# A change to a kernel

A Trainium2 kernel in raw Bass. Each change is traced through the code before it is run; then its result is given, and at the end why.

## The inputs

From the reference program:

~~~python
D_MODEL = 1024
BATCH = 1
SEQ = 256
DEPTH = 2
HEAD_DIM = 64
GROUP_WIDTH = D_MODEL // 2
GROUP_HEADS = GROUP_WIDTH // HEAD_DIM
RW_HEADS = GROUP_HEADS
RW_DIM = GROUP_WIDTH
DECAY_LORA = 64
AAA_LORA = 64
GATE_LORA = 128
RW_GN_EPS = 64e-5
MLA_HEADS = GROUP_HEADS
MLA_NOPE = HEAD_DIM
MLA_ROPE = HEAD_DIM // 2
MLA_V = HEAD_DIM
MLA_Q_RANK = D_MODEL // 4
MLA_KV_RANK = D_MODEL // 8
FOX_HEADS = GROUP_HEADS
FOX_DIM = GROUP_WIDTH
MOBA_HEADS = GROUP_HEADS
MOBA_DIM = GROUP_WIDTH
MOBA_BLOCK = 256
MOBA_TOPK = 3
MOBA_Q_CHUNK = 32
Q_BLOCK = 128
ROPE_THETA = 10000.0
NORM_EPS = 1e-6
D_FF = 256 * ((8 * D_MODEL // 3 + 255) // 256)
N_EXPERTS = 8
TOP_K = 2
D_EXPERT = 7 * D_MODEL // 2
RW_SIZES = (RW_DIM, RW_DIM, RW_DIM, DECAY_LORA, AAA_LORA, GATE_LORA)
RW_COLS = sum(RW_SIZES)
MLA_SIZES = (MLA_Q_RANK, MLA_KV_RANK, MLA_ROPE)
IN0_COLS = RW_COLS + sum(MLA_SIZES)
FOX_SIZES = (FOX_DIM, FOX_DIM, FOX_DIM, FOX_HEADS)
FOX_COLS = sum(FOX_SIZES)
D_MIX = D_MODEL
def setup_inputs(seed=0):
    out = dict(first_inputs(seed))
    for name, value in second_inputs(seed + 1).items():
        if name != "x":
            out[name + "_2"] = value
    return out
def setup_inputs(seed=0):
    import zlib
    import numpy as np
    out = dict(_drawn_inputs(seed))
    spreads = {}
    factors = {'rw_lnx_b_0': 2.743,
     'mla_qnorm_0': 2.702,
     'norm_gain_2': 4.323,
     'conv_b_2': 3.519,
     'gate_a_b_2': 35.868,
     'gate_x_b_2': 26.529}
    for name, (base, spread) in spreads.items():
        noise = np.random.default_rng([zlib.crc32(name.encode()), seed]).standard_normal(out[name].shape)
        drawn = base * np.exp(spread * noise) if base else spread * noise
        out[name] = __import__('jax').numpy.asarray(drawn.astype(out[name].dtype))
    for name, factor in factors.items():
        out[name] = (out[name] * factor).astype(out[name].dtype)
    return out
~~~

## The kernel

This version passes the check below. Parts that the changes do not touch are left out, as marked.

~~~python
from contextlib import ExitStack
import numpy as np
import concourse.bass as bass
from concourse import mybir
F32 = mybir.dt.float32
F32R = mybir.dt.float32r
BF16 = mybir.dt.bfloat16
I32 = mybir.dt.int32
ALU = mybir.AluOpType
ACT = mybir.ActivationFunctionType
AX_X = mybir.AxisListType.X
P = 128
T = 256
TT = T // P
D = 1024
DC = D // P
# ... lines 17 to 19 left out
GC = GW // P
E = 8
RING = 5
DEEP = 7
SLOT = 2048
# ... lines 25 to 27 left out
MOE_STEPS = 14
MOE_SLOTS = 3 * MOE_STEPS
QN = 8 * MOE_STEPS
PAIRS = 3
N_EARLY = N_IN0 + N_OUT + N_FFN + N_IN1 + N_OUT
N_MOE = E * MOE_SLOTS
# ... lines 34 to 43 left out
def rope_table(n_rot, theta, period, first=0):
# ... lines 45 to 53 left out
def rope_partner(n_rot, period, first=0):
# ... lines 55 to 89 left out
    for name, rot, theta, period, first in (("mla", 32, 1e4, 128, 64), ("full", 64, 1e4, 64, 0), ("part", 16, 5e5, 64, 0)):
# ... lines 91 to 98 left out
def program(nc, x_dram, const_dram, param_dram, w_dram, out_dram, const_at):
    ctx = ExitStack()
    with ctx:
        def sb(name, cols, dt=F32):
            return ctx.enter_context(nc.sbuf_tensor(name, [P, cols], dt))
        def sem(name):
            return ctx.enter_context(nc.semaphore(name))
        with nc.sbuf_tensor("weight_ring", [P, DEEP * SLOT], F32) as ring:
            pass
        with ExitStack() as over:
            over.enter_context(nc.sbuf_tensor("ring_start", [P, 3 * SLOT], F32))
            scratch_b = over.enter_context(nc.sbuf_tensor("rwkv_scratch", [P, 7168], F32))
        with ExitStack() as over:
            pair_low = [over.enter_context(nc.sbuf_tensor(f"moe_pair_low{i}", [P, 2 * SLOT], F32R)) for i in range(PAIRS)]
            down_low = [over.enter_context(nc.sbuf_tensor("moe_down_low0", [P, SLOT], F32R))]
        split_ring = [sb(f"split_ring{i}", SLOT, F32R) for i in range(DEEP)]
        whi = split_ring[RING:]
# ... lines 116 to 118 left out
        with nc.sbuf_tensor("moe_down_high0", [P, SLOT], F32R) as down_high0:
            pass
        with nc.sbuf_tensor("late_y_low", [P, DC * T], F32R) as ylo_:
            pass
        yc_ = sb("ycat", DC * T)
# ... lines 124 to 126 left out
        with nc.sbuf_tensor("late_y_high", [P, DC * T], F32R) as yhi_:
# ... lines 128 to 134 left out
        with ExitStack() as over:
            over.enter_context(nc.sbuf_tensor("parameters_start", [P, par_at["wa2"][0]], F32))
            late_high = [over.enter_context(nc.sbuf_tensor(f"late_high{i}", [P, SLOT], F32R)) for i in range(2)]
        with ExitStack() as over:
            over.enter_context(nc.sbuf_tensor("parameters_first", [P, par_at["wa2"][0]], F32))
# ... lines 140 to 142 left out
        tiny = sb("tiny", 192)
# ... lines 144 to 146 left out
        with nc.sbuf_tensor("arena", [P, ARENA], F32) as arena:
            pass
        with ExitStack() as over:
            over.enter_context(nc.sbuf_tensor("arena_start", [P, ARENA - 4 * SLOT - 4 * 512 - T], F32))
            ohT = over.enter_context(nc.sbuf_tensor("onehot_turned", [P, T], F32R))
            hhi = [over.enter_context(nc.sbuf_tensor(f"hidden_high{i}", [P, 512], F32R)) for i in range(2)]
            hlo = [over.enter_context(nc.sbuf_tensor(f"hidden_low{i}", [P, 512], F32R)) for i in range(2)]
            pair_high0 = over.enter_context(nc.sbuf_tensor("moe_pair_high0", [P, 2 * SLOT], F32R))
            down_high1 = over.enter_context(nc.sbuf_tensor("moe_down_high1", [P, SLOT], F32R))
# ... lines 156 to 162 stand in the diff
        uhi = uhi_[:, :].rearrange("p (c t) -> p c t", c=DC)
        ulo = ulo_[:, :].rearrange("p (c t) -> p c t", c=DC)
        u_parts, y_parts = (uhi, ulo), [x[:, :].rearrange("p (c t) -> p c t", c=DC) for x in (yhi_, ylo_)]
        xhi, xlo = [[x[:, i * D:(i + 1) * D].rearrange("p (c s) -> p c s", c=DC) for i in range(2)] for x in (uhi_, ulo_)]
        ycat = yc_[:, :].rearrange("p (c t) -> p c t", c=DC)
# ... lines 168 to 174 left out
        def col(name, i):
            a, _ = par_at[name]
# ... lines 177 to 180 left out
            def take(self, n):
                a = self.at
                self.at += n
                assert self.at <= ARENA, self.at
                return arena[:, a:a + n]
        def chunks(ap, c):
            return ap.rearrange("p (c t) -> p c t", c=c)
        banks = [ctx.enter_context(nc.psum_tensor(f"bank{i}", [P, 512], F32)) for i in range(8)]
        loaded = sem("inputs_loaded")
        tables_loaded = sem("tables_loaded")
# ... lines 191 to 198 stand in the diff
        flag_ready = sem("expert_passes_known")
        names = ("squares_ready", "std_ready", "u_half", "u_ready", "h_ready", "y_ready",
                 "zero_ready",
# ... lines 202 to 206 left out
                 "fox_z", "fox_e", "fox_d", "stick_z", "stick_l", "stick_n", "stick_arg", "stick_w",
                 "conv_done", "lru_gates", "lru_a", "lru_t", "lru_q", "lru_s", "lam_in", "lam_e", "lam_c",
                 "gate_done", "y_piece",
                 "router_l", "router_e", "router_sel", "tok_major", "onehot", "moe_yhi", "moe_ohT",
                 "moe_tab", "moe_gu", "moe_sig", "moe_hid", "moe_down", "moe_x", "moe_y", "moe_ytok",
                 "moe_gt", "moe_gtt", "moe_g", "moe_sc", "moe_add", "moe_end",
                 "act_hi", "act_lo", "moe_xh", "moe_h", "moe_tr", "moe_hh", "ffn_h", "ffn_hh", "moe_act", "moe_vec", "ffn_gate", "ffn_gu", "ffn_sig", "ffn_hid", "ffn_down", "out_ready")
        S = {n: sem(n) for n in names}
        class Channel:
# ... lines 216 to 222 left out
            def fill(self, ins):
                ins.then_inc(self.filled, 1)
                self.np += 1
                return self.np
            def take(self, eng):
                eng.wait_ge(self.filled, self.nc + 1)
                return banks[self.which[self.nc % len(self.which)]]
            def free(self, ins):
                ins.then_inc(self.freed, 1)
                self.nc += 1
                return self.nc
        A = Channel((0, 1, 6, 7), sem("psum_for_scalar"), sem("scalar_read_psum"))
        V = Channel((2, 3, 4, 5), sem("psum_for_vector"), sem("vector_read_psum"))
        class Step:
            def __init__(self, eng, chain):
                self.eng, self.chain, self.n, self.said = eng, chain, 0, {}
            def own(self, ins):
                self.n += 1
                ins.then_inc(self.chain, 1)
                self.eng.wait_ge(self.chain, self.n)
            def lone(self, ins):
                self.n += 1
                ins.then_inc(self.chain, 1)
            def settle(self):
                self.eng.wait_ge(self.chain, self.n)
            def say(self, ins, name):
                self.said[name] = self.said.get(name, 0) + 1
                ins.then_inc(S[name], 1)
# ... lines 251 to 334 left out
        hq = chunks(ah.take(GC * T), GC)
        hk = chunks(ah.take(GC * T), GC)
        hv = ah.take(TT * GW).rearrange("p (a n) -> p a n", a=TT)
        gate = chunks(ah.take(DC * T), DC)
        cq, ck = [chunks(ah.take(2 * T), 2) for _ in range(2)]
        cv = ah.take(TT * T).rearrange("p (a n) -> p a n", a=TT)
        LRU = ah.at
        bx = chunks(ah.take(2 * T), 2)
# ... lines 343 to 345 left out
        zl, zb = [ah.take(4 * 384).rearrange("p (h n) -> p h n", h=4) for _ in range(2)]
        zw = zb
        LOGITS = ah.at
        late_Lg = [ah.take(384) for _ in range(NH)]
        late_PT = [arena[:, LRU + i * 384:LRU + (i + 1) * 384] for i in range(NH)]
        assert LRU + NH * 384 <= LRU + 10 * T + 4 * 384
        hra, hrb = arena[:, LOGITS:LOGITS + 2 * T], arena[:, LOGITS + 2 * T:LOGITS + 4 * T]
        assert a1.at <= ARENA - (NL + 4) * 384
        lam_t = tiny[:, 16:44]
        lam_s = tiny[:, 164:168]
        nmx = tiny[:, 80:96].rearrange("p (n k) -> p n k", k=2)
        zsum = tiny[:, 96:112].rearrange("p (n k) -> p n k", k=2)
        rz = tiny[:, 112:128].rearrange("p (n k) -> p n k", k=2)
        LATE_ORDER = (8, 10, 11, 0, 1, 2, 3, 12, 4, 5, 9, 13, 6, 7) + tuple(range(N_IN2, N_IN2 + N_OUT))
# ... lines 360 to 366 stand in the diff
        for q in range(QN):
# ... lines 368 to 387 stand in the diff
        @block.tensor
        def _(pe):
            wn = [0, 0]
# ... lines 391 to 398 left out
            def parts(n, late, inner):
                pair = (high_of[late][n % len(high_of[late])], split_ring[place(n, late)])
# ... lines 401 to 406 left out
            def operand_piece(c):
                if c in operand["first"]:
                    pe.wait_ge(S["act_lo"], operand["first"].pop(c))
            def project(ch, late=0, order=range(DC), x=u_parts):
                n = wn[late]
                pe.wait_ge(split[late], n + 1)
                h, l = parts(n, late, DC)
                bank = ch.claim(pe)[:, :].rearrange("p (j t) -> p j t", j=2)
                for j in range(2):
                    cols = slice(j * P, (j + 1) * P)
                    for i, c in enumerate(order):
                        operand_piece(c)
                        last = mm3(bank[:, j, :], (h[:, c, cols], l[:, c, cols]), (x[0][:, c, :], x[1][:, c, :]), i == 0, i == DC - 1)
                consumed[late, n] = (ch.filled, ch.fill(last))
                wn[late] += 1
            def project_tok(ch, late=0):
                n = wn[late]
                pe.wait_ge(split[late], n + 1)
                h, l = parts(n, late, DC)
                bank = ch.claim(pe)[:, :].rearrange("p (a n) -> p a n", a=TT)
                for a in range(TT):
                    rows = slice(a * P, (a + 1) * P)
                    for c in range(DC):
                        operand_piece(c)
                        last = mm3(bank[:, a, :], (uhi[:, c, rows], ulo[:, c, rows]), (h[:, c, :], l[:, c, :]), c == 0, c == DC - 1)
                consumed[late, n] = (ch.filled, ch.fill(last))
                wn[late] += 1
# ... lines 434 to 467 left out
            def rope(x, n, which):
                for c in range(0, n, 2):
                    bank = V.claim(pe)
                    V.fill(mm(bank[:, :], C(f"partner_{which}"), x[:, c:c + 2, :]))
# ... lines 472 to 538 left out
            for a in range(TT):
                lo, hi = a * P, (a + 1) * P
# ... lines 541 to 713 left out
            passes = pe.value_load(passes_i[0:1, 0:1], min_val=1, max_val=2)
            for name in ("moe_gu", "moe_down"):
                mm(banks[4][:, 0:P], zero16[:, :], zero16[:, :]).then_inc(S[name], QN)
            with pe.Fori(0, passes) as ps:
                ex0, steps0, slots0 = pe.snap(ps * E), pe.snap(ps * QN), pe.snap(ps * N_MOE)
                adds0 = pe.snap(ps * (4 * E))
                def gate_up(q):
# ... lines 721 to 728 left out
                    last.then_inc(S["moe_gu"], 1)
                def turn(q):
                    pe.wait_ge(S["moe_h"], steps0 + (q + 1))
                    if q:
                        pe.wait_ge(S["moe_hid"], steps0 + q)
# ... lines 734 to 736 left out
                def down(q):
                    e, j = divmod(q, MOE_STEPS)
                    pe.wait_ge(S["moe_hid"], steps0 + (q + 1))
# ... lines 740 to 746 stand in the diff
                            cols = slice(o * 512, (o + 1) * 512)
                            last = mm3(banks[4 + o][:, :], (hhi[q % 2][:, rows], hlo[q % 2][:, rows]), (h[:, f, cols], l[:, f, cols]),
                                       j == 0 and f == 0, False)
                    last.then_inc(S["moe_down"], 1)
# ... lines 751 to 803 left out
            pe.wait_ge(S["moe_end"], 1)
            norm(4)
            for l in range(2):
# ... lines 807 to 809 left out
                def evacuated(slots_ago=0):
                    pe.wait_ge(A.freed, A.np - slots_ago)
                def scores(h):
                    bank = V.claim(pe)
                    b, c = HD * (h % 2), h // 2
                    q, k = hq[b:b + HD, c, :], hk[b:b + HD, c, :]
                    mm(bank[:, 0:P], q[:, 0:P], k[:, 0:P])
                    V.fill(mm(bank[:, P:P + T], q[:, P:T], k))
                def turned(h):
                    pe.wait_ge(S["prob_ready"], n0 + h + 1)
                    bank = A.claim(pe)
                    for lo in (0, P, 2 * P):
                        last = tr(bank[:, lo:lo + P], late_Lg[h][:, lo:lo + P])
                    return A.fill(last)
# ... lines 824 to 840 left out
                project(A, 1)
                evacuated(1)
                for h in range(4):
                    b, c = HD * (h % 2), h // 2
                    q, k = cq[b:b + HD, c, :], ck[b:b + HD, c, :]
                    bank = V.claim(pe)
                    mm(bank[:, 0:T], k[:, 0:P], q)
                    V.fill(mm(bank[:, T:T + P], k[:, P:T], q[:, P:T]))
                project(A, 1)
                project(A, 1)
# ... lines 851 to 865 stand in the diff
                scores(1)
                project_tok(A, 1)
# ... lines 868 to 875 stand in the diff
                        o = bank[HD * (h % 2):HD * (h % 2) + HD, :]
# ... lines 877 to 889 stand in the diff
                weighted(0, first)
                project(A, 1)
                third = turned(5)
                turned(6)
                fourth = turned(7)
                weighted(2, second)
                project(A, 1)
# ... lines 897 to 901 left out
        def _(act):
            st = Step(act, sem("scalar_step"))
            def a_(out, in_, f, **kw):
                return act.activation(out, in_, f, **kw)
# ... lines 906 to 908 left out
            def hi(n, late=0):
                lands, k = (late_landed if late else landed), place(n, late)
                turn = sum(place(i, late) == k for i in range(n + 1))
                act.wait_ge(lands[k], 16 * turn)
                bufs = high_of[late]
                if n >= len(bufs):
                    act.wait_ge(*consumed[late, n - len(bufs)])
                a_(bufs[n % len(bufs)][:, :], raw_slot(k), ACT.Copy).then_inc(high[late], 1)
# ... lines 917 to 939 left out
            onecol = tiny[:, 132:133]
# ... lines 941 to 986 left out
            for dst, bias in ((logd, "w0"), (iclr, "a0"), (g_, None)):
                for j2 in range(2):
                    bank = A.take(act)
                    for j in range(2):
                        c = 2 * j2 + j
                        if bias:
                            ins = a_(dst[:, c, :], bank[:, j * T:(j + 1) * T], ACT.Sigmoid, bias=col(bias, c))
                        else:
                            ins = a_(dst[:, c, :], bank[:, j * T:(j + 1) * T], ACT.Copy)
# ... lines 996 to 1045 left out
            for i in range(1, FFN_STEPS):
# ... lines 1047 to 1049 left out
                a_(sigb[h], banks[h][:, :], ACT.Silu).then_inc(S["ffn_sig"], 1)
# ... lines 1051 to 1053 left out
            a_(sigb[0], banks[0][:, :], ACT.Silu).then_inc(S["ffn_sig"], 1)
# ... lines 1055 to 1079 left out
            hi(N_EARLY - 1)
# ... lines 1081 to 1085 left out
            st.say(a_(ex, ex, ACT.Exp), "router_e")
            act.wait_ge(flag_ready, 1)
            passes = act.value_load(passes_i[0:1, 0:1], min_val=1, max_val=2)
            with act.Fori(0, passes) as ps:
                ex0, steps0 = act.snap(ps * E), act.snap(ps * QN)
                turns0 = {n: act.snap(ps * (16 * n)) for n in sorted({moe_landing(*x)[2] for x in moe_order})}
                def moe_hi(kind, q):
# ... lines 1093 to 1099 stand in the diff
                    for o in range(2):
                        at = (e % 2) * D + o * 512
                        a_(uhi_[:, at:at + 512], banks[6 + o][:, :], ACT.Copy).then_inc(S["moe_xh"], 1)
                def hidden_high(q):
                    act.wait_ge(S["moe_tr"], steps0 + (q + 1))
                    a_(hhi[q % 2][:, 0:T], banks[3][:, 0:T], ACT.Copy).then_inc(S["moe_hh"], 1)
                def expert_out(e):
# ... lines 1107 to 1113 stand in the diff
                    e, j = divmod(q, MOE_STEPS)
                    act.wait_ge(S["moe_gu"], steps0 + (QN + q + 1))
                    a_(sigb[q % 2][:, 0:T], banks[q % 2][:, 0:T], ACT.Silu).then_inc(S["moe_sig"], 1)
                    if q >= 1:
                        hidden_high(q - 1)
                        moe_hi("down", q - 1)
                    if e and j == 1:
                        expert_out(e - 1)
                    if q + 2 < QN:
                        moe_hi("gate", q + 2)
# ... lines 1124 to 1127 left out
                    if q + 2 < QN:
                        moe_hi("up", q + 2)
                    if j == 8 and e + 1 < E:
                        gathered(e + 1)
# ... lines 1132 to 1150 stand in the diff
                    st.lone(a_(L_[:, 0:P], L_[:, 0:P], ACT.Exp, bias=nmx[:, h, 0:1], accum_out=zsum[:, h, 0:1]))
                    st.say(a_(L_[:, P:384], L_[:, P:384], ACT.Exp, bias=nmx[:, h, 1:2], accum_out=zsum[:, h, 1:2]), "exp_done")
                def piece(c):
                    cols = slice(c * T, (c + 2) * T)
                    act.wait_ge(S["y_piece"], st.said.get("late_hi", 0) + 1)
# ... lines 1156 to 1165 stand in the diff
                    A.free(a_(dst[:, 1, :], bank[:, T:2 * T], ACT.Sigmoid, bias=col(bias, 2 * l + 1)))
                st.settle()
                act.wait_ge(A.freed, A.nc)
# ... lines 1169 to 1229 stand in the diff
        @block.vector
        def _(dve):
            st = Step(dve, sem("vector_step"))
            tt, ts, stt, cp = dve.tensor_tensor, dve.tensor_scalar, dve.scalar_tensor_tensor, dve.tensor_copy
            rstd = yc_[:, 0:T]
            st.lone(dve.memset(tiny[:, 130:131], EPS))
            st.lone(dve.memset(tiny[:, 131:132], GN_EPS))
            st.lone(dve.memset(tiny[:, 132:133], 1.0))
            st.lone(dve.memset(tiny[:, 133:134], 0.0))
            st.lone(dve.memset(zero16[:, :], 0.0))
            st.settle()
            st.say(dve.memset(tiny[:, 134:135], 0.0), "zero_ready")
            def norm(k, a_count, dst=None, name="u_ready"):
                dst = uT if dst is None else dst
                dve.wait_ge(A.freed, a_count)
                st.own(dve.reciprocal(rstd, rstd))
                for c in range(DC):
                    ins = stt(dst[:, c, :], hT[:, c, :], col("gains", k * DC + c), rstd, ALU.mult, ALU.mult)
# ... lines 1248 to 1254 left out
            def lo(n, late=0):
                dve.wait_ge(high[late], n + 1)
                k = place(n, late)
                high_ = high_of[late][n % len(high_of[late])]
                tt(split_ring[k][:, :], raw_slot(k), high_[:, :].bitcast(F32), ALU.subtract).then_inc(split[late], 1)
# ... lines 1260 to 1264 left out
            def attention(n0, scale, mask, y0):
                m384 = C(mask)
                for i in range(NH + LAG + 2):
                    if i < NH:
                        bank = V.take(dve)
                        if i >= NL:
                            dve.wait_ge(A.filled, done["attention", n0] + i - NL + 1)
# ... lines 1272 to 1282 left out
            def rope(x, n, which, ta, tb, into=None):
                cos2, sin2 = [C(f"{f}_{which}").rearrange("p (o t) -> p o t", o=1).broadcast_to([P, 2, T]) for f in ("cos", "sin")]
                ta, tb = chunks(ta, 2), chunks(tb, 2)
                for c in range(0, n, 2):
                    bank = V.take(dve)
                    x2 = x[:, c:c + 2, :]
                    V.free(tt(ta, bank[:, :].rearrange("p (c t) -> p c t", c=2), sin2, ALU.mult))
                    st.own(tt(tb, x2, cos2, ALU.mult))
                    dve.wait_ge(V.freed, V.nc)
                    if into is None:
                        st.say(tt(x2, ta, tb, ALU.add), "rope_done")
                    else:
                        st.lone(tt(into[0:HD, 0, c:c + 2, :], ta[0:HD], tb[0:HD], ALU.add))
                        st.say(tt(into[HD:P, 1, c:c + 2, :], ta[HD:P], tb[HD:P], ALU.add), "rope_done")
                    st.wait_said("rope_done")
# ... lines 1298 to 1300 left out
            def residual(ahead, late=0):
                for n in range(N_OUT):
# ... lines 1303 to 1305 left out
                    ins = tt(hT[:, 2 * n:2 * n + 2, :], hT[:, 2 * n:2 * n + 2, :], bank[:, :], ALU.add)
# ... lines 1307 to 1341 left out
            dve.wait_ge(A.freed, done["mla_std"])
# ... lines 1343 to 1358 left out
            dve.wait_ge(A.freed, done["mla"])
# ... lines 1360 to 1373 left out
            for c in range(GC):
                ins = ts(kkr[:, c, :], rw[:, 4 + c, :], col("kkp", c), None, ALU.mult)
# ... lines 1376 to 1382 left out
            dve.wait_ge(A.freed, done["lora"])
# ... lines 1384 to 1400 left out
            dve.wait_ge(A.freed, done["kk"])
# ... lines 1402 to 1405 left out
            for c in range(GC):
                ins = stt(bon[:, c, :], rw[:, c, :], col("rkp", c), k2[:, c, :], ALU.mult, ALU.mult)
# ... lines 1408 to 1423 left out
            for a in range(TT):
                if a:
                    dve.wait_ge(A.freed, done["y", 0])
# ... lines 1427 to 1441 left out
                for n, m in enumerate(LEVELS):
# ... lines 1443 to 1445 left out
                    if n + 1 < len(LEVELS):
                        lT = C(f"levelT{LEVELS[n + 1]}").rearrange("p (o s) -> p o s", o=1).broadcast_to([P, NH, P])
                        if n:
                            dve.wait_ge(A.freed, done["levels", a] + 2 * n)
# ... lines 1450 to 1458 left out
                if a == 0:
                    bank = V.take(dve)
                    dve.wait_ge(S["exp_out"], 1)
                    for c in range(GC):
                        ins = stt(Sbd[:, c, :], bank[:, c * P:(c + 1) * P], fend[:, c:c + 1], C("same_head"), ALU.mult, ALU.mult)
# ... lines 1464 to 1470 left out
            dve.wait_ge(A.freed, done["y", 1])
# ... lines 1472 to 1477 left out
            dve.wait_ge(A.freed, done["gn"])
# ... lines 1479 to 1492 left out
            def ffn_step(s, n):
# ... lines 1494 to 1496 left out
                cp(hhi[s][:, :], hf[s]).then_inc(S["ffn_hh"], 1)
# ... lines 1498 to 1535 left out
            dve.wait_ge(A.freed, done["l1"])
# ... lines 1537 to 1587 left out
            cp(passes_i[:, :], mcnt[:, 1:2]).then_inc(flag_ready, 1)
            dve.wait_ge(flag_ready, 1)
            passes = dve.value_load(passes_i[0:1, 0:1], min_val=1, max_val=2)
            with dve.Fori(0, passes) as ps:
                ex0, steps0, slots0 = dve.snap(ps * E), dve.snap(ps * QN), dve.snap(ps * N_MOE)
                adds0 = dve.snap(ps * (4 * E))
                def choose(e):
                    if e:
                        dve.wait_ge(S["moe_gt"], ex0 + e)
                    cp(cur, table[:, bass.ds(ex0 + e, 1), :].rearrange("p o k -> p (o k)")).then_inc(S["moe_tab"], 1)
# ... lines 1598 to 1600 left out
                def moe_lo(kind, q):
                    raw_, low_, high_ = moe_place(kind, q)
                    dve.wait_ge(moe_high_ready, slots0 + (moe_at[kind, q] + 1))
                    tt(low_, raw_, high_.bitcast(F32), ALU.subtract).then_inc(moe_split, 1)
                def gathered(e):
                    for o in range(2):
                        at = (e % 2) * D + o * 512
                        dve.wait_ge(S["moe_xh"], ex0 * 2 + (2 * e + o + 1))
                        ins = tt(ulo_[:, at:at + 512], banks[6 + o][:, :], uhi_[:, at:at + 512].bitcast(F32), ALU.subtract)
                        ins.then_inc(S["moe_x" if o else "moe_vec"], 1)
                def hidden(q):
                    dve.wait_ge(S["moe_sig"], steps0 + (q + 1))
                    tt(hf[q % 2][:, 0:T], sigb[q % 2][:, 0:T], banks[q % 2][:, T:2 * T], ALU.mult).then_inc(S["moe_h"], 1)
                def hidden_low(q):
                    dve.wait_ge(S["moe_hh"], steps0 + (q + 1))
                    tt(hlo[q % 2][:, 0:T], banks[3][:, 0:T], hhi[q % 2][:, 0:T].bitcast(F32), ALU.subtract).then_inc(S["moe_hid"], 1)
                def expert_out(e):
                    for o in range(2):
                        cols = slice(o * 512, (o + 1) * 512)
                        dve.wait_ge(S["moe_yhi"], ex0 * 2 + (2 * e + o + 1))
                        stt(ylo[:, cols], banks[4 + o][:, :], gslot[:, 0:1], yhi[:, cols].bitcast(F32), ALU.mult, ALU.subtract)\
                            .then_inc(S["moe_ytok"], 1)
                def add(e, quarters):
                    for c2 in quarters:
                        dve.wait_ge(S["moe_sc"], adds0 + (4 * e + c2 + 1))
# ... lines 1626 to 1632 stand in the diff
                    e, j = divmod(q, MOE_STEPS)
                    hidden(q)
                    if q >= 1:
                        hidden_low(q - 1)
                        moe_lo("down", q - 1)
                    if q + 2 < QN:
                        moe_lo("gate", q + 2)
                    if e and j == 1:
                        expert_out(e - 1)
                    if q + 2 < QN:
# ... lines 1643 to 1651 left out
                moe_lo("down", QN - 1)
                hidden_low(QN - 1)
                expert_out(E - 1)
# ... lines 1655 to 1665 stand in the diff
            for l in range(2):
                norm(5 + l, done["norm", 5 + l])
                wl = l * (N_IN2 + N_OUT)
                n0 = (3 + l) * NH
                operand_lo(uT_)
                def logits(h):
                    bank = V.take(dve)
                    V.free(stt(late_Lg[h], bank[:, 0:384], HD ** -0.5, m384, ALU.mult, ALU.add))
                    dve.wait_ge(V.freed, V.nc)
                    st.lone(dve.tensor_reduce(nmx[:, h, 0:1], late_Lg[h][:, 0:P], AX_X, ALU.max, negate=True))
                    st.say(dve.tensor_reduce(nmx[:, h, 1:2], late_Lg[h][:, P:384], AX_X, ALU.max, negate=True), "nmax_ready")
                def norms(h):
                    dve.wait_ge(S["exp_done"], n0 + h + 1)
                    st.say(dve.reciprocal(rz[:, h, :], zsum[:, h, :]), "rz_ready")
                def gated(c):
                    st.say(tt(ycat[:, c:c + 2, :], ycat[:, c:c + 2, :], gate[:, c:c + 2, :], ALU.mult), "y_piece")
                def piece(c):
# ... lines 1683 to 1689 stand in the diff
                    st.own(ts(xc[:, c, :], bx[:, c, :], w(3), col("convb", 2 * l + c), ALU.mult, ALU.add))
                    for j in range(3):
# ... lines 1692 to 1769 stand in the diff
                dve.wait_ge(V.freed, V.nc)
                dve.wait_ge(A.freed, done["gate1", l])
# ... lines 1772 to 1777 stand in the diff
                    V.free(tt(hT[:, 2 * n:2 * n + 2, :], hT[:, 2 * n:2 * n + 2, :], bank[:, :], ALU.add))
                dve.wait_ge(V.freed, V.nc)
                st.say(dve.memset(tiny[:, 135:136], 0.0), "h_ready")
            norm(7, done["norm", 7], name="out_ready")
        @block.gpsimd
        def _(pool):
            st = Step(pool, sem("pool_step"))
# ... lines 1785 to 1791 left out
        def _(sp):
            sp.dma_start(hT_[:, :], x_dram).then_inc(loaded, 16)
            c_head = const_at["same_head"][0]
            p_head = par_at["wa2"][0]
            sp.dma_start(cst[:, 0:c_head], const_dram[:, 0:c_head]).then_inc(loaded, 16)
            sp.dma_start(par[:, 0:p_head], param_dram[:, 0:p_head]).then_inc(loaded, 16)
            for n in range(N_EARLY):
                if n == 3:
                    sp.dma_start(cst[:, c_head:], const_dram[:, c_head:]).then_inc(tables_loaded, 16)
                    sp.dma_start(par[:, p_head:], param_dram[:, p_head:]).then_inc(tables_loaded, 16)
                if n >= RING:
                    sp.wait_ge(*consumed[0, n - RING])
                if n == N_IN0 + 3:
                    sp.wait_ge(S["y_ready"], 1)
                sp.dma_start(raw_slot(place(n)), w_dram[n]).then_inc(landed[place(n)], 16)
            sp.wait_ge(*consumed[0, N_EARLY - 1])
            def moe_load(kind, q):
                sp.dma_start(moe_place(kind, q)[0], w_dram[moe_row(kind, q)]).then_inc(moe_landing(kind, q)[0], 16)
            for x in moe_order[:FIRST]:
                moe_load(*x)
            sp.wait_ge(flag_ready, 1)
            passes = sp.value_load(passes_i[0:1, 0:1], min_val=1, max_val=2)
# ... lines 1814 to 1820 stand in the diff
                    moe_load(kind, q)
                sp.wait_ge(S["moe_gu"], steps0 + 2 * QN)
                for x in moe_order[:FIRST]:
                    moe_load(*x)
            for x in moe_order[:FIRST]:
                landing, _, each = moe_landing(*x)
                sp.wait_ge(landing, passes * (16 * each) + 16)
# ... lines 1828 to 1835 stand in the diff
            sp.wait_ge(S["out_ready"], 1)
            sp.dma_start(out_dram, uT_[:, :]).then_inc(stored, 16)
            sp.wait_ge(stored, 16)
def kernel(**inputs):
# ... lines 1840 to 1844 left out
    def slots(m):
        return m.reshape(DC, P, -1, SLOT_COLS).transpose(2, 1, 0, 3).reshape(-1, P, SLOT)
    def down_slots(m):
        return m.reshape(-1, 2, P, D).transpose(0, 2, 1, 3).reshape(-1, P, SLOT)
# ... lines 1849 to 1913 left out
~~~

## The check

Each version is built for the chip and then run in the instruction-level simulator with its race detector on. The run must end, and the outputs must be finite and agree with the reference within bounds. A version can fail by a data race, a semaphore race, a deadlock, NaN or inf, wrong values, a read of memory that it has not written, or a refusal by the build. The simulator fills memory that was never written with NaN and refuses most reads of bytes that still belong to an earlier tile. The race detector takes semaphore waits and drains, with what follows from them, as order. Queue order serves between TensorE's matmuls and transposes, except in the row-tile case below; on another engine it does not order a compute instruction's write after an earlier compute instruction's read, whatever the distance. It also counts as data races, when nothing orders them, two engines on one PSUM bank and 32-partition quadrant, reads included; two matmuls from different row tiles of one tiling mode into one bank and quadrant; and two Pool instructions in which different Q7 cores both read or both write the same 16 partitions, the cores being counted from each operand's start partition. A wait on an engine's compute instruction covers its earlier compute instructions. Most reads of SBUF or PSUM bytes last written under another tensor's name are refused, padding included.

## Change 1, to the kernel above

~~~diff
--- before.py
+++ after.py
@@ -156,7 +156,7 @@
             down_low.append(over.enter_context(nc.sbuf_tensor("moe_down_low1", [P, SLOT], F32R)))
         down_raw = [ring[:, 6 * SLOT:7 * SLOT], arena[:, ARENA - SLOT:ARENA]]
         pair_high, down_high = [pair_high0, pair_high1], [down_high0, down_high1]
-        high_of = (whi, whi + late_high)
+        high_of = (whi, split_ring[:2] + late_high)
         uT_ = sq_
         hT = hT_[:, :].rearrange("p (c t) -> p c t", c=DC)
         uT = sq_[:, :].rearrange("p (c t) -> p c t", c=DC)
@@ -191,8 +191,8 @@
         stored = sem("output_stored")
         landed = [sem(f"weights_landed{i}") for i in range(RING)]
         gate_landed, up_landed = [[sem(f"moe_{k}_landed{i}") for i in range(PAIRS)] for k in ("gate", "up")]
-        down_landed = [sem(f"moe_down_landed{i}") for i in range(2)]
-        late_landed = [sem(f"late_weights_landed{i}") for i in range(RING)]
+        down_landed = [sem(f"moe_down_landed{i}") for i in range(3)]
+        late_landed = {i: sem(f"late_weights_landed{i}") for i in (4, 5, 6, 2, 3)}
         high = [sem("weights_high_ready"), sem("late_weights_high_ready")]
         split = [sem("weights_split"), sem("late_weights_split")]
         moe_high_ready, moe_split = sem("moe_weights_high_ready"), sem("moe_weights_split")
@@ -360,7 +360,7 @@
         consumed = {}
         done = {}
         def place(n, late=0):
-            return n % RING if late else (n + 1) % RING
+            return (4, 5, 6, 2, 3)[n % RING] if late else (n + 1) % RING
         def raw_slot(i):
             return ring[:, i * SLOT:(i + 1) * SLOT]
         moe_order = [("gate", 0), ("up", 0), ("gate", 1), ("up", 1)]
@@ -368,20 +368,24 @@
             moe_order += [("down", q - 1)] * (q >= 1) + [("gate", q + 2), ("up", q + 2)] * (q + 2 < QN)
         moe_order.append(("down", QN - 1))
         moe_at = {x: n for n, x in enumerate(moe_order)}
-        FIRST = 4
+        FIRST, BEFORE = 2, 4
         def moe_row(kind, q):
             e, j = divmod(q, MOE_STEPS)
             at = {"gate": max(3 * j - 1, 0), "up": max(3 * j, 1), "down": min(3 * j + 4, MOE_SLOTS - 1)}[kind]
             return W_MOE + e * MOE_SLOTS + at
         def moe_place(kind, q):
+            if kind == "down" and q == QN - 1:
+                return ring[:, 2 * SLOT:3 * SLOT], pair_low[1][:, 0:SLOT], pair_high[0][:, 0:SLOT]
             if kind == "down":
                 return down_raw[q % 2], down_low[q % 2][:, :], down_high[q % 2][:, :]
             a = SLOT * (kind == "up")
             k = 2 * (q % PAIRS) * SLOT + a
             return ring[:, k:k + SLOT], pair_low[q % PAIRS][:, a:a + SLOT], pair_high[q % 2][:, a:a + SLOT]
         def moe_landing(kind, q):
+            if kind == "down" and q == QN - 1:
+                return down_landed[2], 1, 1
             if kind == "down":
-                return down_landed[q % 2], q // 2 + 1, QN // 2
+                return down_landed[q % 2], q // 2 + 1, QN // 2 - q % 2
             k = q % PAIRS
             return (gate_landed if kind == "gate" else up_landed)[k], q // PAIRS + 1, len(range(k, QN, PAIRS))
         block = ctx.enter_context(nc.Block())
@@ -740,7 +744,8 @@
                     pe.wait_ge(moe_split, slots0 + (moe_at["down", q] + 1))
                     if j == 0 and e:
                         pe.wait_ge(S["moe_ytok"], ex0 * 2 + 2 * e)
-                    h, l = [x[q % 2][:, :].rearrange("p (f n) -> p f n", f=2) for x in (down_high, down_low)]
+                    _, low_, high_ = moe_place("down", q)
+                    h, l = [x.rearrange("p (f n) -> p f n", f=2) for x in (high_, low_)]
                     for f in range(2):
                         rows = slice(f * P, (f + 1) * P)
                         for o in range(2):
@@ -851,15 +856,15 @@
                 evacuated(1)
                 rope(hq, GC, "part")
                 project(A, 1)
+                project_tok(A, 1)
+                evacuated(1)
+                rope(hk, GC, "part")
                 pe.wait_ge(S["stick_n"], l + 1)
                 for h in range(4):
                     bank = V.claim(pe)
                     mm(bank[:, 0:T], C("neg_tail"), zl[:, h, 0:T], stop=False)
                     mm(bank[:, P:T], C("neg_ones"), zl[:, h, T:T + P], start=False)
                     V.fill(mm(bank[:, T:T + P], C("neg_tail"), zl[:, h, T:T + P]))
-                project_tok(A, 1)
-                evacuated(1)
-                rope(hk, GC, "part")
                 project_tok(A, 1)
                 pe.wait_ge(S["rope_done"], 1 + NH // 2 + GC * (2 + l))
                 scores(0)
@@ -868,8 +873,14 @@
                 scores(2)
                 scores(3)
                 scores(4)
+                project(A, 1)
+                scores(5)
+                scores(6)
+                scores(7)
+                turned(0)
+                first = turned(1)
+                project(A, 1)
                 pe.wait_ge(S["stick_w"], l + 1)
-                evacuated(2)
                 for c in range(2):
                     bank = V.claim(pe)
                     for h in (2 * c, 2 * c + 1):
@@ -877,13 +888,6 @@
                         mm(o[:, 0:T], cv[:, 0, h * HD:(h + 1) * HD], zw[:, h, 0:T], stop=False)
                         last = mm(o[:, P:T], cv[:, 1, h * HD:(h + 1) * HD], zw[:, h, T:T + P], start=False)
                     V.fill(last)
-                project(A, 1)
-                scores(5)
-                scores(6)
-                scores(7)
-                turned(0)
-                first = turned(1)
-                project(A, 1)
                 turned(2)
                 second = turned(3)
                 turned(4)
@@ -1093,7 +1097,12 @@
                     landing, n, each = moe_landing(kind, q)
                     raw_, _, high_ = moe_place(kind, q)
                     act.wait_ge(landing, turns0[each] + 16 * n)
-                    act.wait_ge(S["moe_down" if kind == "down" else "moe_gu"], steps0 + (QN + q - 1))
+                    if kind == "down" and q < QN - 1:
+                        act.wait_ge(S["moe_down"], steps0 + (QN + q - 1))
+                    elif kind == "down":
+                        act.wait_ge(S["moe_gu"], steps0 + (QN + QN - 1))
+                    else:
+                        act.wait_ge(S["moe_gu"], steps0 + (QN + q - 1))
                     a_(high_, raw_, ACT.Copy).then_inc(moe_high_ready, 1)
                 def gathered(e):
                     act.wait_ge(S["moe_g"], ex0 + (e + 1))
@@ -1107,7 +1116,7 @@
                     act.wait_ge(S["moe_down"], steps0 + (QN + (e + 1) * MOE_STEPS))
                     for o in range(2):
                         a_(yhi[:, o * 512:(o + 1) * 512], banks[4 + o][:, :], ACT.Copy, scale=gslot[:, 0:1]).then_inc(S["moe_yhi"], 1)
-                for x in moe_order[:FIRST]:
+                for x in moe_order[:BEFORE]:
                     moe_hi(*x)
                 gathered(0)
                 for q in range(QN):
@@ -1132,19 +1141,19 @@
                 moe_hi("down", QN - 1)
                 hidden_high(QN - 1)
                 expert_out(E - 1)
-            for n in range(3):
-                hi(n, 1)
+            hi(0, 1)
+            hi(1, 1)
             norm(4, 4)
+            hi(2, 1)
             for l in range(2):
                 norm(5 + l, 5 + l)
                 operand_hi(uT_, 5 + l)
                 wl = l * (N_IN2 + N_OUT)
                 n0 = (3 + l) * NH
-                def taken(dst, s):
+                def taken(dst):
                     bank = A.take(act)
                     src = bank[:, :].rearrange("p (a n) -> p a n", a=TT) if dst is hv0 or dst is hv1 or dst is cv else bank[:, :]
                     A.free(a_(dst, src, ACT.Copy))
-                    hi(wl + s + 3, 1)
                 def exps(h):
                     act.wait_ge(S["nmax_ready"], n0 + h + 1)
                     L_ = late_Lg[h]
@@ -1156,10 +1165,13 @@
                     st.said["late_hi"] = st.said.get("late_hi", 0) + 1
                     st.say(a_(yhi_[:, cols], yc_[:, cols], ACT.Copy), "act_hi")
                 hv0, hv1 = hv[:, :, 0:T], hv[:, :, T:2 * T]
-                taken(bx, 0)
+                taken(bx)
                 done["conv", l] = A.nc
-                taken(cq, 1)
-                taken(ck, 2)
+                hi(wl + 3, 1)
+                taken(cq)
+                hi(wl + 4, 1)
+                taken(ck)
+                done["stick_qk", l] = A.nc
                 for dst, bias in ((lr, "gab"), (li, "gxb")):
                     bank = A.take(act)
                     st.lone(a_(dst[:, 0, :], bank[:, 0:T], ACT.Sigmoid, bias=col(bias, 2 * l)))
@@ -1169,61 +1181,72 @@
                 for c in range(2):
                     st.lone(a_(lt[:, c, :], lr[:, c, :], ACT.Tanh, scale=lam_s[:, 2 * l + c:2 * l + c + 1]))
                 st.settle()
-                taken(hq[:, 0:2, :], 3)
+                hi(wl + 5, 1)
+                taken(hq[:, 0:2, :])
+                act.wait_ge(S["stick_z"], l + 1)
+                st.own(a_(zl, zb, ACT.Abs))
+                st.own(a_(zl, zl, ACT.Exp, scale=-1.0))
+                st.say(a_(zl, zl, ACT.Ln, bias=onecol), "stick_l")
+                hi(wl + 6, 1)
+                taken(hq[:, 2:4, :])
+                done["rope_q", l] = A.nc
                 for c in range(2):
                     ins = a_(la[:, c, :], lr[:, c, :], ACT.Exp, scale=lam_s[:, 2 * l + c:2 * l + c + 1])
                     if c:
                         st.say(ins, "lru_a")
                     else:
                         st.lone(ins)
-                taken(hq[:, 2:4, :], 4)
-                done["rope_q", l] = A.nc
-                act.wait_ge(S["stick_z"], l + 1)
-                st.own(a_(zl, zb, ACT.Abs))
-                st.own(a_(zl, zl, ACT.Exp, scale=-1.0))
-                st.say(a_(zl, zl, ACT.Ln, bias=onecol), "stick_l")
-                taken(hk[:, 0:2, :], 5)
+                hi(wl + 7, 1)
+                taken(hk[:, 0:2, :])
+                hi(wl + 8, 1)
+                taken(hk[:, 2:4, :])
+                done["rope_k", l] = A.nc
                 act.wait_ge(S["lru_q"], l + 1)
                 st.say(a_(lq, lq, ACT.Sqrt), "lru_s")
-                taken(hk[:, 2:4, :], 6)
-                done["rope_k", l] = A.nc
-                taken(cv, 7)
-                taken(hv0, 8)
+                hi(wl + 9, 1)
+                taken(cv)
+                hi(wl + 10, 1)
+                taken(hv0)
                 act.wait_ge(S["stick_arg"], l + 1)
                 st.say(a_(zw, zw, ACT.Exp), "stick_w")
-                taken(hv1, 9)
+                hi(wl + 11, 1)
                 exps(0)
                 exps(1)
-                taken(gate[:, 4:6, :], 10)
+                taken(hv1)
+                hi(wl + 12, 1)
                 exps(2)
                 exps(3)
                 exps(4)
+                taken(gate[:, 4:6, :])
                 evac(late_PT[0], 384)
                 evac(late_PT[1], 384)
-                taken(gate[:, 6:8, :], 11)
+                hi(wl + 13, 1)
                 exps(5)
                 exps(6)
                 exps(7)
+                taken(gate[:, 6:8, :])
                 evac(late_PT[2], 384)
                 evac(late_PT[3], 384)
                 evac(late_PT[4], 384)
+                hi(wl + 14, 1)
+                st.settle()
+                act.wait_ge(A.freed, A.nc)
+                st.say(a_(gate[:, 4:8, :], gate[:, 4:8, :], ACT.Silu), "gate_done")
                 bank = A.take(act)
-                ins = a_(gate[:, 0:2, :], bank[:, :], ACT.Silu)
-                A.free(ins)
+                A.free(a_(gate[:, 0:2, :], bank[:, :], ACT.Silu))
                 done["gate0", l] = A.nc
-                hi(wl + 15, 1)
                 evac(late_PT[5], 384)
                 evac(late_PT[6], 384)
                 evac(late_PT[7], 384)
-                st.say(a_(gate[:, 4:8, :], gate[:, 4:8, :], ACT.Silu), "gate_done")
                 piece(4)
                 piece(6)
+                hi(wl + 15, 1)
                 bank = A.take(act)
                 A.free(a_(gate[:, 2:4, :], bank[:, :], ACT.Silu))
                 done["gate1", l] = A.nc
-                hi(wl + 16, 1)
                 piece(0)
                 piece(2)
+                hi(wl + 16, 1)
                 for n in range(wl + 17, min(wl + 21, N_LATE)):
                     hi(n, 1)
             norm(7, 7)
@@ -1626,7 +1649,7 @@
                         tt(hT[:, 2 * c2:2 * c2 + 2, :], hT[:, 2 * c2:2 * c2 + 2, :], banks[(2, 6, 7, 2)[c2]][:, :], ALU.add)\
                             .then_inc(S["moe_add"], 1)
                 choose(0)
-                for x in moe_order[:FIRST]:
+                for x in moe_order[:BEFORE]:
                     moe_lo(*x)
                 gathered(0)
                 for q in range(QN):
@@ -1655,11 +1678,12 @@
                 add(E - 1, range(4))
             st.say(dve.memset(tiny[:, 160:161], 0.0), "moe_end")
             st.say(dve.memset(tiny[:, 156:157], 0.0), "h_ready")
-            for n in range(3):
-                lo(n, 1)
+            lo(0, 1)
+            lo(1, 1)
             norm(4, done["norm", 4], dst=hT, name="u_ready")
             st.wait_said("u_ready")
             st.say(dve.memset(tiny[:, 157:158], 0.0), "h_ready")
+            lo(2, 1)
             m384 = C("dilated")
             m01 = C("stick01").rearrange("p (o n) -> p o n", o=1).broadcast_to([P, 4, 384])
             madd = C("stick_add").rearrange("p (o n) -> p o n", o=1).broadcast_to([P, 4, 384])
@@ -1683,7 +1707,6 @@
                     cols = slice(c * T, (c + 2) * T)
                     dve.wait_ge(S["act_hi"], st.said["act_lo"] + 1)
                     st.say(tt(ylo_[:, cols], yc_[:, cols], yhi_[:, cols].bitcast(F32), ALU.subtract), "act_lo")
-                lo(wl + 3, 1)
                 dve.wait_ge(A.freed, done["conv", l])
                 for c in range(2):
                     w = lambda j: col("convw", (2 * l + c) * 4 + j)
@@ -1692,78 +1715,79 @@
                         sh = 3 - j
                         st.own(stt(xc[:, c, sh:T], bx[:, c, 0:T - sh], w(j), xc[:, c, sh:T], ALU.mult, ALU.add))
                 st.say(dve.memset(tiny[:, 161:162], 0.0), "conv_done")
+                lo(wl + 3, 1)
                 lo(wl + 4, 1)
                 lo(wl + 5, 1)
-                lo(wl + 6, 1)
                 for h in range(4):
                     bank = V.take(dve)
                     V.free(ts(zb[:, h, :], bank[:, 0:384], HD ** -0.5, None, ALU.mult))
                 dve.wait_ge(V.freed, V.nc)
                 st.say(dve.memset(tiny[:, 158:159], 0.0), "stick_z")
+                lo(wl + 6, 1)
+                dve.wait_ge(S["stick_l"], l + 1)
+                st.own(stt(zl, zb, 0.0, zl, ALU.max, ALU.add))
+                st.say(tt(zl, zl, m01, ALU.mult), "stick_n")
+                dve.wait_ge(A.freed, done["rope_q", l])
+                rope(hq, GC, "part", hra, hrb)
                 lo(wl + 7, 1)
                 dve.wait_ge(S["lru_a"], l + 1)
                 st.own(ts(lq, lt, -1.0, 1.0, ALU.mult, ALU.add))
                 st.own(dve.reciprocal(lq, lq))
                 st.say(stt(lq, lt, -2.0, lq, ALU.mult, ALU.mult), "lru_q")
+                lo(wl + 8, 1)
+                st.own(tt(zb, zb, madd, ALU.add))
                 st.own(tt(lu, li, xc, ALU.mult))
-                lo(wl + 8, 1)
-                dve.wait_ge(S["stick_l"], l + 1)
-                st.own(stt(zl, zb, 0.0, zl, ALU.max, ALU.add))
-                st.say(tt(zl, zl, m01, ALU.mult), "stick_n")
-                dve.wait_ge(A.freed, done["rope_q", l])
-                rope(hq, GC, "part", hra, hrb)
-                st.own(tt(zb, zb, madd, ALU.add))
+                dve.wait_ge(A.freed, done["rope_k", l])
+                rope(hk, GC, "part", hra, hrb)
+                for h in range(4):
+                    bank = V.take(dve)
+                    V.free(tt(zw[:, h, :], zb[:, h, :], bank[:, 0:384], ALU.add))
+                dve.wait_ge(V.freed, V.nc)
+                st.say(dve.memset(tiny[:, 159:160], 0.0), "stick_arg")
                 lo(wl + 9, 1)
                 dve.wait_ge(S["lru_s"], l + 1)
                 st.own(tt(lu, lu, lq, ALU.mult))
                 for c in range(2):
                     st.lone(dve.tensor_tensor_scan(ycat[:, GC + c, :], la[:, c, :], lu[:, c, :], 0.0, ALU.mult, ALU.add))
                 lo(wl + 10, 1)
-                for h in range(4):
-                    bank = V.take(dve)
-                    V.free(tt(zw[:, h, :], zb[:, h, :], bank[:, 0:384], ALU.add))
-                dve.wait_ge(V.freed, V.nc)
-                st.say(dve.memset(tiny[:, 159:160], 0.0), "stick_arg")
-                dve.wait_ge(A.freed, done["rope_k", l])
-                rope(hk, GC, "part", hra, hrb)
-                lo(wl + 11, 1)
                 logits(0)
                 logits(1)
-                lo(wl + 12, 1)
+                lo(wl + 11, 1)
+                norms(0)
+                norms(1)
                 logits(2)
                 logits(3)
                 logits(4)
-                norms(0)
-                norms(1)
+                lo(wl + 12, 1)
+                norms(2)
+                norms(3)
+                norms(4)
+                logits(5)
+                logits(6)
+                logits(7)
+                lo(wl + 13, 1)
+                norms(5)
+                norms(6)
+                norms(7)
                 for c in range(2):
                     bank = V.take(dve)
                     V.free(cp(ycat[:, GC + 2 + c, :], bank[:, 0:T]))
-                lo(wl + 13, 1)
-                logits(5)
-                logits(6)
-                logits(7)
-                norms(2)
-                norms(3)
-                norms(4)
-                lo(wl + 14, 1)
-                norms(5)
-                norms(6)
-                norms(7)
                 bank = V.take(dve)
                 V.free(cp(ycat[:, 0, :], bank[:, 0:T]))
-                lo(wl + 15, 1)
-                bank = V.take(dve)
-                V.free(cp(ycat[:, 1, :], bank[:, 0:T]))
+                lo(wl + 14, 1)
                 dve.wait_ge(V.freed, V.nc)
                 st.settle()
                 dve.wait_ge(S["gate_done"], l + 1)
                 gated(4)
                 gated(6)
+                bank = V.take(dve)
+                V.free(cp(ycat[:, 1, :], bank[:, 0:T]))
+                dve.wait_ge(V.freed, V.nc)
                 dve.wait_ge(A.freed, done["gate0", l])
                 gated(0)
                 piece(4)
                 piece(6)
-                lo(wl + 16, 1)
+                lo(wl + 15, 1)
                 for c in range(2):
                     bank = V.take(dve)
                     V.free(cp(ycat[:, 2 + c, :], bank[:, 0:T]))
@@ -1772,6 +1796,7 @@
                 gated(2)
                 piece(0)
                 piece(2)
+                lo(wl + 16, 1)
                 for n in range(N_OUT):
                     lo_if(wl + 17 + n, 1)
                     bank = V.take(dve)
@@ -1814,7 +1839,9 @@
             with sp.Fori(0, passes) as ps:
                 steps0 = sp.snap(ps * QN)
                 for kind, q in moe_order[FIRST:]:
-                    if kind == "down":
+                    if kind == "down" and q == QN - 1:
+                        sp.wait_ge(S["moe_gu"], steps0 + (QN + QN - 2))
+                    elif kind == "down":
                         sp.wait_ge(S["moe_down"], steps0 + (QN + q - 1))
                     elif kind == "gate":
                         sp.wait_ge(S["moe_gu"], steps0 + (QN + q - 2))
@@ -1828,8 +1855,9 @@
             def late_row(n):
                 l, i = divmod(n, N_IN2 + N_OUT)
                 return W_LATE + l * (N_IN2 + N_OUT) + LATE_ORDER[i]
-            sp.wait_ge(S["moe_end"], 1)
             for n in range(N_LATE):
+                if n == 2:
+                    sp.wait_ge(S["moe_down"], passes * QN + QN)
                 if n >= RING:
                     sp.wait_ge(*consumed[1, n - RING])
                 sp.dma_start(raw_slot(place(n, 1)), w_dram[late_row(n)]).then_inc(late_landed[place(n, 1)], 16)
~~~

### Trace

1. The hunks in order.
- `high_of[1]`: late high buffers become `split_ring[0]`, `split_ring[1]`, `late_high0`, `late_high1`.
- Semaphores: `down_landed` has 3; `late_landed` is a dict keyed 4, 5, 6, 2, 3.
- `place(n, 1)`: late raw slots follow (4,5,6,2,3).
- `FIRST, BEFORE = 2, 4`. The last down (q = 111, QN = 112) goes to ring slot 2, `pair_low[1]` and `pair_high[0]`, with `down_landed[2]`.
- PE `down`: operands come from `moe_place`.
- PE late part: `rope(hk)` before the `neg_tail` matmuls; the `zw` matmuls after `scores(7)` and the gate projections; `evacuated(2)` removed.
- Act `moe_hi`: new wait for the last down. Act and DVE prologues use `BEFORE`.
- Act and DVE late part: `hi`/`lo` and evacuations reordered; `hi(2,1)`, `lo(2,1)` after norm 4.
- SP: last down waits on `moe_gu`; the `moe_end` wait is replaced by a `moe_down` wait at n == 2.

2. Layout. `ring` is released before `pair_low`, `down_low0` and `split_ring` are allocated, so all share one start: `split_ring[k]` is slot k, `pair_low[i]` slots 2i and 2i+1, `down_low0` slot 6. Late raw slots 2 to 6 and late highs 0, 1 are disjoint. `late_landed[k]` is indexed only by values of `place`. This closes.

3. Counts. Even downs 0..110 are 56 = QN//2; odd downs 1..109 are 55 = `QN // 2 - q % 2`; the last has one. `turns0` collects 38, 37, 56, 55 and 1, so every lookup has a key. The new down operands are [P, 2048] APs, and the rearrangement with f=2 fits.

4. Does the last down overwrite live data in a pass? Slot 2 belongs to gate q%3 = 1, last q = 109. SP waits `moe_gu` >= steps0+112+110, meaning `gate_up(109)` is finished. `pair_high[0]` last serves q = 110; Act waits steps0+223, meaning `gate_up(110)` is finished. `gate_up(111)` uses slots 0, 1 and `pair_high[1]`. Act has already waited for steps0+224 in its last loop trip, so no hang results. Closed within one pass.

5. Start of a pass with FIRST = 2. SP loads gate 0 and up 0, then the loop starts with gate 1, waiting `moe_gu` >= steps0+111. The PE zero matmul supplies 112 before its loop, so the wait is met. Act and DVE still convert four operands, gated by landings. No cycle.

6. What happens between passes? At the end SP waits `moe_gu` >= steps0+224, loads slots 0 and 1, and in a second pass issues gate 1 into slot 2 on `moe_gu` >= 112+111 = 223, already met. `down(111)` of the first pass may still be unread there: Act's copy, DVE's subtraction and the PE read come after `gate_up(111)`, and nothing printed makes SP wait for `moe_down`. With `passes` = 2 this is a race on slot 2. With `passes` = 1 the loop does not come round.

7. Which value does `passes` take? It is copied from `mcnt`, whose lines are left out. 256 tokens with top 2 of 8 experts average 64 per expert. The 128-row token slots suggest that a second pass needs one expert above 128, twice the mean. The printed inputs do not show such a skew, though they do not exclude it.

8. From the experts to the late weights, one pass. Late n = 0, 1 go to slots 4, 5, last used by q = 110 and released by the `moe_gu` 224 wait. SP also waits for the surplus gate 0/up 0 landings, so `hi(0,1)` and `hi(1,1)`, which wait on later loads, write slots 0 and 1 after those DMAs and after `gate_up(111)`. n = 2 uses slot 6, then 2 and 3; `passes * QN + QN` is 224 for one pass, exactly the initial 112 plus 112 downs. `hi(2,1)` into `late_high0` follows that load. Act issues `hi(0,1)` after `expert_out`, so `moe_end` is not blocked.

9. Channel orders. A, on both sides, from hq0: hq0, hq2, hk0, hk2, cv, hv0, hv1, gate 4, PT0, PT1, gate 6, PT2–4, gate 0, PT5–7, gate 2. V: four stick scores, two rope hq, two rope hk, four `neg_tail`, scores 0–7, two `zw`, then the weighted banks. DVE takes exactly this: rope hq, rope hk, `zw`, logits 0–7, two copies to `ycat`, then 0, 1, 2, 3. They agree.

10. Deadlock, first part (wl = 0; `hi(n)` waits `consumed[n-4]`). bx is freed before `hi(3)`; conv precedes `lo(3)`; lr and li need conv only. hq0 needs `lo(3)`, and stick scores need li freed. Act then takes hq0 and waits `stick_z`, which DVE says after `lo(5)`; `hi(5)` is earlier. `stick_l` precedes `hi(6)` and DVE's `lo(6)` waits for it. hk2 needs `lo(6)`, done before rope hq. cv needs `lo(7)`, whose `hi(7)` needs only hq0. `lru_q` precedes DVE's `rope_k` wait, and Act frees hk2 before waiting `lru_q`. No cycle.

11. Middle. `neg_tail` follows rope hk on PE as on DVE. hv0 needs `lo(8)`, before `stick_arg`. hv1 needs `lo(9)`; `hi(9)` waits hk0 only. Scores 0, 1 feed `exps(0)`, `exps(1)` before Act takes hv1. `norms(0..1)` follow `lo(11)`, whose `hi(11)` precedes the exps. Gate 4 needs `lo(10)`. Norms 2–4 need exps 2–4, before Act takes gate 4. Logits 5–7 precede `lo(13)`, whose `hi(13)` follows PT1, so PE can finish scores 5–7 first. Gate 6 needs `lo(11)`.

12. End. `lo(14)` needs `hi(14)` after PT4, while `weighted(0)` needs PT1 freed. `gate_done` is said before gate 0 is taken, after `act.wait_ge(A.freed, A.nc)`. DVE's `gated(4)`, `gated(6)` release Act's pieces. The `ycat` 1 bank needs turned 5–7, which Act drains without DVE. Gate 2 needs `lo(13)`. `hi(15)` and `hi(16)` wait gate 6 and gate 0, both earlier. Layer 1 starts at 18; `hi(17..20)` covers 18–20. No cycle.

13. Removed `evacuated(2)`: is `cv` written before the `zw` matmuls? `stick_w` is said after `taken(cv)` on Act, and a wait on it covers the earlier instruction. Closed.

14. Arena overlays. `late_PT` covers 3072 columns from LRU. `evac(late_PT[0])` follows `exps(4)`, waiting on `nmax_ready`; the DVE scan is earlier, so the recurrence operands are finished. PT6 and PT7 reach `zl`; PE's `neg_tail` precedes the fills Act takes. `zb` lies above PT. `hra`/`hrb` overlap `late_Lg`, and both ropes precede `logits(0)`. `zb` is changed after `stick_l`, so Act's Abs has finished.

15. Copies: gated(4) follows `V.freed` and `settle`, covering scan and copies; gated(0) follows the second `V.freed` wait after `ycat` 1. Closed.

16. Weighing. The only fault found is the second-pass load of gate 1 over the last down, which needs `passes` = 2, possible but not indicated. Otherwise the riskiest new access is the late load of slots 6, 2 and 3, closed by `sp.wait_ge(S["moe_down"], passes * QN + QN)`. The forecast is a pass, with a data race on slot 2 as the alternative.

Verdict before the run: it passes the check (chance of passing: 69 in 100).

### Result

The version passed the check.

## Why change 1 passed

A near version failed with a semaphore race:

~~~text
SemaphoreRace: SP (I-20432) increments semaphore 115:moe_down_landed1 from 880 to 896 and is not ordered after Activation (I-15120)'s wait for it >= 880, which can be met by SP (I-20426) (incremented it to 880) and also by this update: on hardware the wait may pass after either.
~~~

From that version to this one:

~~~diff
--- before.py
+++ after.py
@@ -192,5 +192,5 @@
         landed = [sem(f"weights_landed{i}") for i in range(RING)]
         gate_landed, up_landed = [[sem(f"moe_{k}_landed{i}") for i in range(PAIRS)] for k in ("gate", "up")]
-        down_landed = [sem(f"moe_down_landed{i}") for i in range(2)]
+        down_landed = [sem(f"moe_down_landed{i}") for i in range(3)]
         late_landed = {i: sem(f"late_weights_landed{i}") for i in (4, 5, 6, 2, 3)}
         high = [sem("weights_high_ready"), sem("late_weights_high_ready")]
@@ -383,6 +383,8 @@
             return ring[:, k:k + SLOT], pair_low[q % PAIRS][:, a:a + SLOT], pair_high[q % 2][:, a:a + SLOT]
         def moe_landing(kind, q):
+            if kind == "down" and q == QN - 1:
+                return down_landed[2], 1, 1
             if kind == "down":
-                return down_landed[q % 2], q // 2 + 1, QN // 2
+                return down_landed[q % 2], q // 2 + 1, QN // 2 - q % 2
             k = q % PAIRS
             return (gate_landed if kind == "gate" else up_landed)[k], q // PAIRS + 1, len(range(k, QN, PAIRS))
~~~

The riskiest point is the early load of the last down, q = 111. SP now issues it on `sp.wait_ge(S["moe_gu"], steps0 + (QN + QN - 2))`, i.e. 222 in pass one, so that wait shows `gate_up(109)` and PE's work before it finished, and SP's wait before it, for down 110, shows `down(108)` and PE's work before that, `gate_up(110)` included; neither shows `down(109)`. Act's landing wait for q = 109 comes in its trip q = 110, and the first PE work that needs what Act does after that wait is `down(109)`, so nothing orders it before that load.

On a shared `down_landed[1]`, q = 109 is the 55th odd down (880) and q = 111 the 56th (896): the two values in the near version's message. The line that prevents this is `return down_landed[2], 1, 1`, with `QN // 2 - q % 2` keeping the odd count at 55 per pass.

Before the change q = 111 also used `down_landed[1]`, but its load waited `moe_down` >= 222. That means `down(109)` was finished, and so was Act's wait for 880.

Deciding rule, from the message: an increment must be ordered after any earlier wait it could also satisfy, or after the increments which that wait counted. The Trainium skill's DMA page agrees: with two DMAs in flight on one semaphore, the later one's early engine completions can fill the earlier one's count. This version on a chip: not run.

The trace in hindsight. The forecast was right, but the trace did not name the real danger. Step 3 counted 56, 55 and 1 correctly without asking why q = 111 needs its own semaphore; step 4 tested the early load only for overwritten buffers and a hang.

The second-pass fault of step 6 stands in the passing version on the printed lines: if `passes` is 2, gate 1 waits for 223, already met, and nothing printed protects slot 2. The result does not show a second pass, so that doubt stays open. Step 7 had to guess at `passes`, because the lines that set `mcnt` are left out; step 14's `zl` overlap and the bank orders of step 9 also rest partly on left-out lines.

The result settles the deadlock doubts of steps 10 to 12 for this run.

To carry over. When a DMA's issue is moved to an earlier wait, check its landing semaphore as well as its buffer: where the earlier load's consumer waits for a count that leaves the new load out, that consumer must have passed its wait, or the earlier loads that this wait counts must be known to have landed, before the new load may increment the same semaphore, or the load needs a semaphore of its own with the per-pass counts adjusted.
